# A change to a kernel

A Trainium2 kernel in raw Bass. Each change is traced through the code before it is run; then its result is given, and at the end why.

## The inputs

From the reference program:

~~~python
D_MODEL = 1024
BATCH = 1
SEQ = 512
DEPTH = 1
N_MIXERS = 2
N_ATTN_LAYERS = (DEPTH + N_MIXERS - 1) // N_MIXERS
N_FOURIER_LAYERS = DEPTH // N_MIXERS
N_DIFF_HEADS = 8
DIFF_HEAD_DIM = D_MODEL // N_DIFF_HEADS // 2
DIFF_V_DIM = 2 * DIFF_HEAD_DIM
Q_BLOCK = 128
N_FOURIER_GROUPS = 4
FOURIER_GROUP_DIM = D_MODEL // N_FOURIER_GROUPS
N_EXPERT_GROUPS = 4
EXPERTS_PER_GROUP = 4
N_EXPERTS = N_EXPERT_GROUPS * EXPERTS_PER_GROUP
EXPERT_TOP_K = 2
D_EXPERT = D_MODEL // 2
N_ADA = 6
ADA_INIT_SCALE = 0.5
EPS = 1e-6
DEPTH_2 = 2
N_ATTN_HEADS = 8
HEAD_DIM = D_MODEL // 16
ATTN_DIM = N_ATTN_HEADS * HEAD_DIM
FORGET_BIAS_MEAN = 3.0
POOL_WINDOWS = (2, 4, 8, 16)
N_POOL_GROUPS = len(POOL_WINDOWS)
POOL_GROUP_DIM = D_MODEL // 8
POOL_DIM = N_POOL_GROUPS * POOL_GROUP_DIM
EVEN_IN_DIM = 3 * ATTN_DIM + N_ATTN_HEADS + POOL_DIM
EVEN_MIX_DIM = ATTN_DIM + POOL_DIM
CONV_DIM = D_MODEL
CONV_WIDTH = 31
D_FF = 2816
FFN_CONV_WIDTH = 3
N_EVEN = (DEPTH_2 + 1) // 2
def setup_inputs(seed=0):
    out = dict(first_inputs(seed))
    for name, value in second_inputs(seed + 1).items():
        if name != "x":
            out[name + "_2"] = value
    return out
def setup_inputs(seed=0):
    import zlib
    import numpy as np
    out = dict(_drawn_inputs(seed))
    spreads = {}
    factors = {'norm_mix': 5.969,
     'norm_ffn': 4.306,
     'attn_lam_q1': 200.0,
     'attn_lam_k1': 53.16,
     'attn_lam_q2': 8.0,
     'attn_lam_k2': 8.0,
     'attn_subln': 6.316,
     'router_group_b': 8.0,
     'router_expert_b': 8.0,
     'even_q_norm_g_2': 6.118,
     'even_k_norm_g_2': 4.964,
     'odd_dw_b_2': 3.254,
     'odd_ln_b_2': 6.627,
     'ffn_conv_b_2': 3.172}
    for name, (base, spread) in spreads.items():
        noise = np.random.default_rng([zlib.crc32(name.encode()), seed]).standard_normal(out[name].shape)
        drawn = base * np.exp(spread * noise) if base else spread * noise
        out[name] = __import__('jax').numpy.asarray(drawn.astype(out[name].dtype))
    for name, factor in factors.items():
        out[name] = (out[name] * factor).astype(out[name].dtype)
    return out
~~~

## The kernel

This version passes the check below. Parts that the changes do not touch are left out, as marked.

~~~python
from contextlib import ExitStack
import concourse.bass as bass
from concourse import mybir
F32 = mybir.dt.float32
F32R = mybir.dt.float32r
I32 = mybir.dt.int32
U32 = mybir.dt.uint32
ALU = mybir.AluOpType
ACT = mybir.ActivationFunctionType
AX = mybir.AxisListType
P = 128
T = 512
NT = T // P
D = 1024
KC = D // P
H = 8
# ... lines 17 to 22 left out
FC = FF // P
WIN = (2, 4, 8, 16)
TAPS = 31
SLOTS = 4
AHEAD = 2
RING = 12
# ... lines 29 to 31 left out
EPS = 1e-6
BIG = 1e30
LAST_FIRST = [KC - 1, KC - 2] + list(range(KC - 2))
A_GROUPS = 32 // SLOTS
STREAM_B = 180
POOL_TAPS = 9
# ... lines 38 to 46 left out
class Cols:
    def __init__(self, widths):
        self.at, self.n = {}, 0
        for name, w in widths:
            self.at[name] = (self.n, w)
            self.n += w
# ... lines 53 to 59 stand in the diff
              ("subln", 1), ("lam", 4), ("router_b", NG + NE), ("even_norm", KC), ("b_f", H),
              ("q_norm", 1), ("k_norm", 1), ("pool_scale", NG), ("odd_norm", KC), ("dw_b", KC),
              ("ln_g", KC), ("ln_b", KC), ("dw_w", KC * TAPS), ("ffn_norm", 2 * KC),
              ("ffn_w", 2 * FC * 2 * 3), ("ffn_b", 2 * FC * 2)])
class Stream:
    def __init__(self, sem, name, src, raw, hi, lo, loaded=None, before=0):
        self.src, self.raw, self.hi, self.lo = src, raw, hi, lo
        self.loaded = [sem(f"{name}_loaded{s}") for s in range(SLOTS)] if loaded is None else loaded
        self.before = before
# ... lines 69 to 71 left out
    def load(self, sp, i, c, src_i=None):
        s = c % SLOTS
        j = i if src_i is None else src_i
# ... lines 75 to 77 left out
    def split_hi(self, act, i, c):
        s = c % SLOTS
        act.wait_ge(self.loaded[s], i * 16 + (self.before + 16 * (c // SLOTS + 1)))
# ... lines 81 to 87 left out
    def ready(self, pe, i, c):
# ... lines 89 to 94 left out
class ExpertStream:
# ... lines 96 to 104 left out
    def split_hi(self, act, base, lap, c):
        loaded, before = self.loaded[c % RING]
        act.wait_ge(loaded, lap * 16 + (before + 16 * (c // RING + 1)))
# ... lines 108 to 113 left out
    def ready(self, pe, base, c):
# ... lines 115 to 119 left out
def build(nc, a, out):
    ctx = ExitStack()
    with ctx:
# ... lines 123 to 126 left out
        const = sb("const", [P, CONST.n])
# ... lines 128 to 136 left out
        tmp = sb("tmp", [P, 4, T])
        ones = sb("ones", [P, P])
# ... lines 139 to 143 left out
        at_p = tmp
        junk = sb("junk", [P, 2, P])
        std, rstd = junk[:, 0], junk[:, 1]
# ... lines 147 to 166 left out
        with ExitStack() as st:
            cond = sb("cond", [P, D], stack=st)
            ada_late = sb("ada_late", [P, SLOTS, D], stack=st)
            rb_kept = sb("rb_kept", [P, T], stack=st)
            with ExitStack() as st2:
                ada = sb("ada", [P, KC, 2, D], stack=st2)
            v = sb("v", [P, NT, D], stack=st)
            hd_qk = sb("hd_qk", [P, 2, 2, T], stack=st)
            at_pt = sb("at_pt", [P, 2, NT, P], stack=st)
            o = sb("o", [P, NT, D], stack=st)
            hd_bias = sb("hd_bias", [P, 2, 2 * T - P], stack=st)
        with ExitStack() as st:
# ... lines 179 to 192 left out
            sel = const[:, CONST["before"].start:CONST["dist"].stop].rearrange("p (h c) -> p h c", h=H)
# ... lines 194 to 208 left out
            act_out = sb("act_out", [P, KC, T], stack=st)
        with ExitStack() as st:
            with ExitStack() as st2:
                h32 = sb("h32", [P, KC, T], stack=st2)
                h_tok = sb("h_tok", [P, NT, D], stack=st2)
# ... lines 214 to 219 stand in the diff
            e_hid = sb("e_hid", [P, FE], stack=st)
            hid_hi = sb("hid_hi", [P, FEC, P], F32R, stack=st)
            hid_lo = sb("hid_lo", [P, FEC, P], F32R, stack=st)
            e_y0 = sb("e_y0", [P, D], stack=st)
            onehot = sb("onehot", [P, 2, NT, P], stack=st)
# ... lines 225 to 236 left out
            e_x = [e_x0, sb("e_x1", [P, D], stack=st)]
            e_y = [e_y0, sb("e_y1", [P, D], stack=st)]
        h_dram = nc.dram_tensor("h_dram", (T, D), F32, kind="Internal").ap()
        y_dram = nc.dram_tensor("y_dram", (2 * T, D), F32, kind="Internal").ap()
        ps = ctx.enter_context(nc.psum_tensor("ps", [P, 8, T], F32))
        SSQ, RB = 7, 6
        def o_bank(h):
            return SSQ if h < 5 else h - 5
# ... lines 245 to 248 left out
        EARLY = CONST["pick"].stop
        LATE_STEPS = 20
        def C(name, i=0, w=None):
            s = CONST[name]
            return const[:, s] if w is None else const[:, s.start + i:s.start + i + w]
        def PR(name, i=0, w=None):
            s = PARAM[name]
            return param[:, s] if w is None else param[:, s.start + i:s.start + i + w]
        def PR_at(name, i, per=1, off=0):
            s = PARAM[name]
            at = i * per + (s.start + off)
            return param[:, at:at + 1] if isinstance(i, int) else param[:, bass.ds(at, 1)]
# ... lines 261 to 275 left out
        x_new, sq_done, sq_free = sems("x_new sq_done sq_free")
        std_done, rstd_done, rms_step, rb_done = sems("std_done rstd_done rms_step rb_done")
# ... lines 278 to 311 left out
        def _(sp):
# ... lines 313 to 358 left out
            for n, m in enumerate(LAST_FIRST):
# ... lines 360 to 363 left out
        def _(act):
            norm = [0]
            def rms_square(n, j, k, ready=None, src=x, sem=x_new):
                if j == 0:
                    sqrt_table()
                if ready is not None:
# ... lines 370 to 384 stand in the diff
                for j, k in enumerate(order):
                    rms_square(n, j, k, ready, src, sem)
            def split_and_square(stream, i, c0, blocks, n, ready, done=0):
                for c in range(KC + 1):
                    if done <= c < blocks:
                        stream.split_hi(act, i, c0 + c + AHEAD)
                    if c:
                        rms_square(n, c - 1, c - 1, ready)
            def rms_std(n):
                act.wait_ge(sq_free, 4 + KC * (n + 1))
                act.activation(std, ps[:, SSQ, 0:P], ACT.Sqrt, bias=C("eps"), scale=1.0 / D).then_inc(std_done, 1)
            def hi_parts(at, bias=None):
                for k in range(KC):
                    act.wait_ge(t_done, at + k + 1)
                    if bias is None:
                        ins = act.activation(h_hi[:, k], tmp[:, k % 4], ACT.Copy)
                    else:
                        ins = act.activation(h_hi[:, k], tmp[:, k % 4], ACT.Identity, bias=bias(k))
                    ins.then_inc(hhi_done, 1)
            act.wait_ge(ones_done, 1)
            act.activation(scrap[:, 1:2], ones[:, 0:1], ACT.Silu)
# ... lines 406 to 409 left out
            for k in range(KC):
                if k == KC // 2:
                    act.wait_ge(in_x1, 16)
                act.wait_ge(sq_free, k + 1)
                act.activation(tmp[:, k % 4], x[:, k], ACT.Square).then_inc(sq_done, 1)
# ... lines 415 to 417 left out
            for k in range(KC):
                act.wait_ge(t_done, k + 1)
                act.activation(h_hi[:, k], tmp[:, k % 4], ACT.Identity, bias=mod[:, k:k + 1]).then_inc(hhi_done, 1)
                sa.split_hi(act, 0, k + 1)
            def stage_bias(h):
                if h >= 2:
                    act.wait_ge(s_free, NT * (h - 1))
                act.activation(hd_bias[:, h % 2], C("dist"), ACT.Copy, scale=C("slope", h, 1)).then_inc(hd_ready, 1)
# ... lines 426 to 439 left out
            def evict_qk(c, bank):
                h, key = (c - KC) // 2, c % 2
                sa.multiplied(act, 0, c)
                act.activation(hd_qk[:, h % 2, key], ps[:, bank], ACT.Copy, scale=1.0 if key else DH ** -0.5)\
                   .then_inc(acc_free, 1)
            def exps(g, half):
                act.wait_ge(nm_ready, g + 1)
                act.activation(at_p[:, g % 2 * 2 + half], at_p[:, g % 2 * 2 + half], ACT.Exp,
                               bias=at_nm[:, g % 2, half:half + 1],
                               accum_out=at_sum[:, g % 2, half:half + 1]).then_inc(exp_ready, 1)
# ... lines 450 to 466 left out
            def o_hi(h):
                act.wait_ge(o_tr, h + 1)
                act.activation(h_hi[:, h], ps[:, o_bank(h)], ACT.Copy, scale=subln[:, 0:1]).then_inc(hhi_done, 1)
            act.wait_ge(lam_mm, 1)
            act.activation(lam_exp[:], ps[:, RB, LAM_AT:LAM_AT + 2], ACT.Exp).then_inc(lam_e, 1)
# ... lines 472 to 480 left out
            for g in range(STEPS):
# ... lines 482 to 487 left out
                if g < CARRY and g % 2:
                    evict_qk(KC + 3 + g // 2, SSQ)
# ... lines 490 to 515 left out
            act.sem_inc(silu_done, 1)
            act.sem_inc(y_evicted, 1)
# ... lines 518 to 547 left out
            with act.Fori(0, n_rounds) as r:
# ... lines 549 to 556 left out
                expert_tokens_hi(r * NE + 1)
                with act.Fori(0, NE // 2 - 1) as m:
                    expert_act(r, m * 2 + 1, 1)
                    expert_act(r, m * 2 + 2, 0)
                expert_act(r, NE - 1, 1)
                hidden_hi(r * NE + (NE - 1))
# ... lines 563 to 573 stand in the diff
            hi_parts(2 * KC)
            for c in range(Q2, Q2 + 3):
                sb_.split_hi(act, 0, c)
            act.wait_ge(f_mm, V_MM + 1)
            act.activation(negc[0:H], ps[0:H, 4], ACT.Copy).then_inc(f_copied, 1)
            sb_.multiplied(act, 0, SLOTS - 1)
# ... lines 580 to 582 left out
            def square_qk(i, key):
                bank = 5 if key else 3 if i else SSQ
# ... lines 585 to 587 left out
                act.activation(sq2[:, key], ps[:, bank], ACT.Square).then_inc(b_sq, 1)
            def ln_qk(i, key):
                act.wait_ge(b_ms, 2 * i + key + 1)
                bank = (SSQ if key else 2) if i else 2 + key
                act.activation(sq2[:, key], ps[:, bank], ACT.Ln, bias=C("eps")).then_inc(b_ln, 1)
            def exp_qk(i, key):
                act.wait_ge(b_ln, 2 * i + key + 1)
                act.activation(sq2[:, key], sq2[:, key], ACT.Exp, scale=-0.5).then_inc(b_rt, 1)
# ... lines 596 to 598 left out
            def pooled_hi(g):
                act.wait_ge(pool_mm, g + 1)
                act.activation(a_hi[:, NG + g], ps[:, SSQ], ACT.Copy, scale=PR("pool_scale", g, 1)).then_inc(hhi_done, 1)
            def g_neg_c(h):
# ... lines 603 to 605 left out
                bank = 0 if h == 0 else 2 if h % 2 else SSQ
                act.activation(nck[:, h % 2], ps[:, bank], ACT.Copy).then_inc(g_nck, 1)
            def g_exps(g):
                n = (g % NT + 1) * P
                act.wait_ge(g_nm, g + 1)
                act.activation(tmp[:, g % 4, 0:n], tmp[:, g % 4, 0:n], ACT.Exp, bias=at_nm[:, g % 2, 0:1],
# ... lines 612 to 619 left out
            def g_out_hi(g):
# ... lines 621 to 623 left out
                act.activation(a_hi[rows, i, q * P:(q + 1) * P], ps[rows, RB, 0:P], ACT.Copy).then_inc(g_hi, 1)
            act.wait_ge(f_step, 2)
            act.activation(fl[:, 2], fl[:, 1], ACT.Exp, scale=-1.0).then_inc(f_exp, 1)
# ... lines 627 to 641 left out
            for g in range(GSTEPS):
                i, t = g // 8, g % 8
                more = i + 1 < H // 2
# ... lines 645 to 678 left out
            def ffn_act(f, n, t_at, i0, c0):
# ... lines 680 to 682 left out
                def up(it, first):
                    for c in range(SLOTS):
                        p, val = c // 2, c % 2
                        if c or not first:
# ... lines 687 to 689 left out
                        act.activation(tmp[:, c], ps[:, c], ACT.Identity,
                                       scale=PR_at("ffn_w", it, 6, 3 * p + (f * 2 + val) * 3 * FC + 2),
                                       bias=PR_at("ffn_b", it, 2, p + (f * 2 + val) * FC)).then_inc(tap0, 1)
                        if val:
                            act.wait_ge(conv_done, it * 4 + (f * 2 * FC + 4 + c))
                            act.activation(tmp[:, c - 1], tmp[:, c - 1], ACT.Silu).then_inc(silu2, 1)
                            act.wait_ge(gv_done, it * 2 + (f * FC + p + 1))
                            at = slice(p, p + 1) if first else bass.ds(it * 2 + p, 1)
                            act.activation(gv_hi[:, at], tmp[:, c:c + 1], ACT.Copy).then_inc(ghi_done, 1)
# ... lines 699 to 709 left out
            rms_squares(5, ready=4 * KC, order=LAST_FIRST)
# ... lines 711 to 713 left out
            def conv_act(it, first):
                for c in range(SLOTS):
                    if c or not first:
                        sb_.split_hi(act, it + 22, 2 + c + AHEAD)
                    if c % 2:
# ... lines 719 to 723 left out
                        for j in range(PE_TAPS):
                            act.activation(diag[:, p, j], C("ident"), ACT.Copy,
                                           scale=PR_at("dw_w", it, 2 * TAPS, p * TAPS + POOL_TAPS + j))\
                               .then_inc(diag_done, 1)
                        act.wait_ge(glu_done, it * 2 + (2 + p + 1))
                        act.activation(part[:, p], glu[:, p, 0:T], ACT.Copy,
                                       scale=PR_at("dw_w", it, 2 * TAPS, p * TAPS)).then_inc(prod_done, 1)
                        for j in range(1, POOL_TAPS):
                            n = p * (POOL_TAPS - 1) + j - 1
                            act.wait_ge(part_step, it * (2 * POOL_TAPS - 2) + (n + 1))
                            act.activation(prod[:, n % 4], glu[:, p, j:j + T], ACT.Copy,
                                           scale=PR_at("dw_w", it, 2 * TAPS, p * TAPS + j)).then_inc(prod_done, 1)
# ... lines 736 to 738 left out
            rms_squares(7, ready=0, src=conv, sem=centred)
            rms_std(7)
            sb_.split_hi(act, 26, 2 + AHEAD)
            for k in range(KC):
                act.wait_ge(t_done, 5 * KC + k + 1)
                act.activation(act_out[:, k], tmp[:, k % 4], ACT.Silu, bias=PR("ln_b", k, 1)).then_inc(ln_silu, 1)
                act.wait_ge(ln_silu, k + 1)
                act.activation(h_hi[:, k], act_out[:, k], ACT.Copy).then_inc(hhi_done, 1)
            split_and_square(sb_, 26, 2, KC, 8, 5 * KC, 1)
            ffn_act(1, 8, 6 * KC, 28, 2)
        @block.tensor
        def _(pe):
# ... lines 751 to 759 stand in the diff
                for t in range(NT):
                    last = pe.matmul(ps[:, bank, t * P:(t + 1) * P], C("pick", t * P, P), rows, start=True, stop=True,
                                     skip_group_check=True)
                last.then_inc(rb_done, 1)
            def unread(n):
                for _ in range(n):
                    pe.matmul(ps[:, 2], C("ident"), const[:, 0:T], start=True, stop=True, skip_group_check=True)
            def rms_sums(n, src=None, first=0):
                for k in range(first, KC):
                    if k == KC - 1:
                        unread(1)
                    rms_sum(n, k, src)
                unread(2)
                pe.wait_ge(rstd_done, n + 1)
                spread(rstd, RB)
                unread(4)
            def parts_made(k, at):
                pe.wait_ge(hlo_done, at + k + 1)
            def product(dst, w, k, first, last, src_hi=None, src_lo=None):
                hi, lo = w
                a_hi = h_hi[:, k] if src_hi is None else src_hi
                a_lo = h_lo[:, k] if src_lo is None else src_lo
                pe.matmul(dst, hi, a_hi, start=first, stop=False, skip_group_check=True)
                pe.matmul(dst, hi, a_lo, start=False, stop=False, skip_group_check=True)
                return pe.matmul(dst, lo, a_hi, start=False, stop=last, skip_group_check=True)
            def two_products(i, c, banks, at=None, stream=sb_, between=None):
                stream.ready(pe, i, c + 1)
                for k in range(KC):
                    if between is not None:
                        between(k)
                    if at is not None and at(k) is not None:
                        parts_made(k, at(k))
# ... lines 792 to 795 left out
            def product_t(dst, w, k, t, first, last):
                hi, lo = w
                tok = slice(t * P, (t + 1) * P)
                pe.matmul(dst, h_hi[:, k, tok], hi, start=first, stop=False, skip_group_check=True)
                pe.matmul(dst, h_lo[:, k, tok], hi, start=False, stop=False, skip_group_check=True)
                return pe.matmul(dst, h_hi[:, k, tok], lo, start=False, stop=last, skip_group_check=True)
            pe.sem_inc(sa.used, SLOTS)
            pe.sem_inc(sq_free, 4)
# ... lines 804 to 806 left out
            pe.wait_ge(rstd_done, 1)
            spread(rstd, RB)
            for k in range(KC):
                sa.ready(pe, 0, k)
# ... lines 811 to 818 left out
            def qk_part(c, bank, half):
                if half == 0:
                    sa.ready(pe, 0, c)
                    if c > KC + 2:
                        pe.wait_ge(acc_free, c - KC)
                for k in range(KC // 2 * half, KC // 2 * (half + 1)):
                    last = product(ps[:, bank], sa.parts(c, k), k, k == 0, k == KC - 1)
                if half:
                    last.then_inc(sa.used, 1)
            def scores(g):
# ... lines 829 to 833 left out
                for half in range(2):
# ... lines 835 to 920 left out
            first = True
            for t in range(NT):
                for j in range(t + 1):
                    pe.matmul(ps[:, RB, t * NE:(t + 1) * NE], C("before") if j == t else ones[:], r16[:, 0, j],
                              start=first, stop=(j == t), skip_group_check=True)
                    first = False
# ... lines 927 to 946 left out
            def turn_hidden(n):
                pe.wait_ge(hid_done, n + 2)
                pe.wait_ge(hid_lo_done, n + 1)
                for f in range(FEC):
                    last = pe.transpose(ps[:, 4, f * P:(f + 1) * P], e_hid[:, f * P:(f + 1) * P], C("ident"))
                last.then_inc(hid_turned, 1)
            def expert_down(base, c0, n):
                pe.wait_ge(hid_lo_done, n + 2)
                pe.wait_ge(y_evicted, n + 1)
                for f in range(FEC):
                    sm.ready(pe, base, c0 + f)
                    for half in range(2):
                        hi, lo = sm.parts(c0 + f, half, T)
                        dst = ps[:, 5 + half]
# ... lines 961 to 975 left out
            pe.sem_inc(sm.used, PARTS_M)
            pe.sem_inc(slots_done, 2)
            pe.sem_inc(e_turned, 2)
            pe.sem_inc(hid_turned, 1)
            pe.wait_ge(rounds_done, 1)
            n_rounds = pe.value_load(rounds[0:1, 0:1], min_val=1, max_val=NT)
            with pe.Fori(0, n_rounds) as r:
                pe.wait_ge(y_evicted, r * NE + 1)
                for s in range(2):
                    pe.wait_ge(onehot_done, r * NE + (s + 1))
                    for t in range(NT):
                        last = pe.matmul(ps[:, RB, s * 4:(s + 1) * 4], onehot[:, s, t], tok_table[:, t, s],
                                         start=(t == 0), stop=(t == NT - 1), skip_group_check=True)
                    last.then_inc(slots_done, 1)
                with pe.Fori(1, NE // 2) as m:
                    for s in range(2):
                        pe.wait_ge(onehot_done, r * NE + m * 2 + (s + 1))
                        for t in range(NT):
                            last = pe.matmul(ps[:, SSQ, bass.ds(m * 8 + s * 4, 4)], onehot[:, s, t],
# ... lines 995 to 1015 left out
            pe.sem_inc(sb_.used, SLOTS)
            pe.wait_ge(y_evicted, n_rounds * NE + 1)
            for t in range(NT):
                pe.wait_ge(y_added, t + 1)
                for k in LAST_FIRST:
                    ins = pe.transpose(ps[:, k, t * P:(t + 1) * P], y_tok[:, 0, t, k * P:(k + 1) * P], C("ident"))
# ... lines 1022 to 1034 stand in the diff
                for k in (2 * c, 2 * c + 1):
                    parts_made(k, 2 * KC)
                    for t in range(NT):
# ... lines 1038 to 1043 stand in the diff
                    last = product(ps[:, bank], sb_.parts(c, k), k, k == 0, k == KC - 1)
                if k1 == KC:
                    last.then_inc(sb_.used, 1)
            def q_part(i, k0, k1):
                if k0 == 0:
                    sb_.ready(pe, 0, Q2 + 3 * i)
# ... lines 1050 to 1053 left out
                in_part(Q2 + 3 * i, 3 if i else SSQ, k0, k1)
            def k_part(i, k0, k1):
                if k0 == 0:
                    sb_.ready(pe, 0, K2 + 3 * i)
# ... lines 1058 to 1062 left out
            def u_part(i, k0, k1):
                if k0 == 0:
                    sb_.ready(pe, 0, U2 + 3 * i)
# ... lines 1066 to 1070 left out
            def mean_square(i, key):
# ... lines 1072 to 1078 left out
                bank = (SSQ if key else 2) if i else 2 + key
                pe.matmul(ps[:, bank], C("pair"), sq2[:, key], start=True, stop=True, skip_group_check=True).then_inc(b_ms, 1)
            def turn_logits():
                pe.wait_ge(f_copied, 1 + 1)
                for t in range(NT):
                    last = pe.transpose(ps[:, RB, t * H:(t + 1) * H], negc[0:H, t * P:(t + 1) * P],
                                        const[0:H, CONST["ident"].start:CONST["ident"].start + H])
                last.then_inc(f_mm, 1)
            def running_sum():
                pe.wait_ge(f_step, 4)
                first = True
                for t in range(NT):
                    for j in range(t + 1):
                        last = pe.matmul(ps[:, RB, (NT + t) * H:(NT + t + 1) * H], C("upto") if j == t else ones[:],
                                         fl[:, 4, j * H:(j + 1) * H], start=first, stop=(j == t), skip_group_check=True)
                        first = False
                last.then_inc(f_mm, 1)
            def turn_sum():
                pe.wait_ge(f_step, 5)
                for t in range(NT):
                    last = pe.transpose(ps[0:H, RB, t * P:(t + 1) * P], cq[:, t], C("ident"))
                last.then_inc(f_mm, 1)
            def g_neg_c(h):
# ... lines 1102 to 1106 left out
                bank = 0 if h == 0 else 2 if h % 2 else SSQ
                pe.matmul(ps[:, bank], sel[0:H, h], negc[0:H], start=True, stop=True, skip_group_check=True).then_inc(g_ck, 1)
            def pooled(g):
# ... lines 1110 to 1114 left out
                pe.matmul(ps[:, SSQ], w_pool[:, g], win[:, g, 16:], start=True, stop=True, skip_group_check=True)\
# ... lines 1116 to 1183 left out
            for g in range(GSTEPS):
                i, t = g // 8, g % 8
                more = i + 1 < H // 2
# ... lines 1187 to 1273 left out
            def taps(q, p):
                pe.wait_ge(glu_done, q + 3)
                pe.wait_ge(diag_done, (q + 1) * PE_TAPS)
                pe.wait_ge(sq_done, q + (MEAN * KC - 1))
# ... lines 1278 to 1294 left out
            pe.sem_inc(pe_taps, 2)
# ... lines 1296 to 1307 left out
        def _(dve):
            def rms_spread(n, mean=False):
                if mean:
                    dve.wait_ge(sq_free, 4 + KC * (n + 1))
                    dve.tensor_scalar(rstd, ps[:, SSQ, 0:P], 1.0 / D, None, ALU.mult).then_inc(rstd_done, 1)
                else:
                    dve.wait_ge(std_done, n + 1 - (n > MEAN))
                    dve.reciprocal(rstd, std).then_inc(rstd_done, 1)
# ... lines 1316 to 1333 left out
            dve.memset(ones[:], 1.0).then_inc(ones_done, 1)
            dve.sem_inc(sa.lo_done, SLOTS)
# ... lines 1336 to 1339 left out
            dve.tensor_scalar(subln[:], PR("subln"), 1.0 - LAM_INIT, None, ALU.mult).then_inc(lam_step, 1)
# ... lines 1341 to 1348 left out
            for k in range(KC):
# ... lines 1350 to 1353 left out
                dve.scalar_tensor_tensor(out=scale1[:, k:k + 1], in0=mod[:, KC + k:KC + k + 1], scalar=1.0,
                                         in1=PR("norm_mix", k, 1), op0=ALU.add, op1=ALU.mult).then_inc(mod_done, 1)
                if k == 0:
                    dve.wait_ge(rb_done, 1)
                    dve.tensor_copy(rb_kept[:], ps[:, RB]).then_inc(rb_copied, 1)
# ... lines 1359 to 1393 left out
            def combined(g):
# ... lines 1395 to 1398 left out
                dve.reciprocal(at_r[:, s], at_sum[:, s]).then_inc(r_ready, 1)
# ... lines 1400 to 1410 left out
            def roots_of_o(h0, h1, n):
                dve.wait_ge(o_std_done, n)
                dve.reciprocal(o_r[:, :, h0:h1], o_std[:, :, h0:h1]).then_inc(o_r_done, 1)
# ... lines 1414 to 1465 left out
            dve.sem_inc(sm.lo_done, RING)
# ... lines 1467 to 1483 left out
            def over(ap, axis, shape):
                return ap.unsqueeze(axis).broadcast_to(shape)
# ... lines 1486 to 1499 left out
            dve.tensor_tensor(r44[:, 0], lg[:, :, 0:NG], over(r4[:, 0], 2, T4), ALU.subtract).then_inc(route_sel, 1)
# ... lines 1501 to 1534 left out
            dve.tensor_scalar(iota_r[:], C("iota"), 1.0, None, ALU.add).then_inc(iota_done, 1)
# ... lines 1536 to 1565 left out
            dve.sem_inc(hid_done, 1)
            dve.sem_inc(hid_lo_done, 1)
            dve.sem_inc(e_lo_done, 1)
            dve.wait_ge(rounds_done, 1)
            n_rounds = dve.value_load(rounds[0:1, 0:1], min_val=1, max_val=NT)
            with dve.Fori(0, n_rounds) as r:
                dve.wait_ge(iota_done, r + 1)
                def slots_of(m):
                    for s in range(2):
                        dve.wait_ge(slots_done, r * NE + m * 2 + (s + 1))
                        dve.tensor_tensor(onehot[:, s], pos1[:, :, bass.ds(m * 2 + s, 1)].broadcast_to([P, NT, P]),
                                          over(iota_r[:], 1, [P, NT, P]), ALU.is_equal).then_inc(onehot_done, 1)
# ... lines 1578 to 1592 left out
                slot_numbers(RB, 0, 2, 0)
# ... lines 1594 to 1596 left out
                slot_numbers(SSQ, 2, NE, 3)
# ... lines 1598 to 1608 left out
                    expert_dve(r, e)
                expert_dve(r, NE - 1)
                hidden_lo(r * NE + (NE - 1))
            dve.wait_ge(sm.lo_done, n_rounds * (12 * NE) + RING)
            dve.sem_inc(sb_.lo_done, SLOTS)
# ... lines 1614 to 1619 stand in the diff
                dve.wait_ge(y_turned, n + 1)
# ... lines 1621 to 1637 stand in the diff
            dve.wait_ge(rb_done, 3)
            normalise(2 * KC, lambda k: gain_e[:, k:k + 1])
            sb_.split_lo(dve, 0, Q2)
            dve.tensor_scalar(gain_q[:], PR("q_norm"), DH ** -0.5, None, ALU.mult).then_inc(f_step, 1)
            dve.wait_ge(rb_done, 4)
            for k in range(KC):
                dve.scalar_tensor_tensor(out=x[:, k], in0=x[:, k], scalar=PR("norm_final", k, 1), in1=ps[:, RB - 1],
# ... lines 1645 to 1647 left out
            dve.tensor_copy(sel[0:H], over(const[0:H, CONST["ident"].start:CONST["ident"].start + H], 2, [H, H, P]))\
# ... lines 1649 to 1652 left out
            dve.tensor_tensor(fl[:, 0].rearrange("p (t h) -> p t h", t=NT),
                              ps[:, RB, 0:NT * H].rearrange("p (t h) -> p t h", t=NT),
                              over(PR("b_f"), 1, [P, NT, H]), ALU.add).then_inc(mix_step, 1)
# ... lines 1656 to 1664 left out
            dve.tensor_copy(cq[:].rearrange("p t h -> p (t h)"), ps[:, RB, NT * H:2 * NT * H]).then_inc(f_step, 1)
            sb_.split_lo(dve, 0, Q2 + 4)
            dve.wait_ge(f_mm, V_MM + 4)
            dve.tensor_scalar(negc[0:H], ps[0:H, RB], -1.0, None, ALU.mult).then_inc(negc_done, 1)
            sb_.split_lo(dve, 0, Q2 + 5)
            def normed_qk(i, key):
                bank = 5 if key else 3 if i else SSQ
                gain = PR("k_norm") if key else gain_q[:, 0:1]
                dve.wait_ge(b_rt, 2 * i + key + 1)
                dve.scalar_tensor_tensor(out=qk2[:, i % 2, key], in0=ps[:, bank], scalar=gain, in1=sq2[:, key],
                                         op0=ALU.mult, op1=ALU.mult).then_inc(qk_new, 1)
            def mix(g):
                w = win[:, g]
                dve.wait_ge(win_step, (g + 1) * (g + 2) // 2)
                dve.tensor_tensor(fix16[:, g % 2], w[:, 16:32], C("invcount", 16 * g, 16), ALU.mult).then_inc(mix_step, 1)
# ... lines 1680 to 1683 left out
            def pooled_lo(g):
                dve.wait_ge(hhi_done, 3 * KC + g + 1)
                dve.scalar_tensor_tensor(out=a_lo[:, NG + g], in0=ps[:, SSQ], scalar=PR("pool_scale", g, 1),
                                         in1=a_hi[:, NG + g].bitcast(F32), op0=ALU.mult, op1=ALU.subtract)\
                   .then_inc(hlo_done, 1)
            def g_biased(g):
# ... lines 1690 to 1696 left out
                dve.tensor_tensor_reduce(out=tmp[:, g % 4, 0:n], in0=ps[:, 0, 0:n], in1=nck[:, h % 2, 0:n], scale=1.0,
# ... lines 1698 to 1703 left out
            def g_normed(g):
                n = (g % NT + 1) * P
                dve.wait_ge(g_exp, g + 1)
                dve.reciprocal(at_r[:, g % 2, 0:1], at_sum[:, g % 2, 0:1]).then_inc(g_r, 1)
                dve.wait_ge(g_r, g + 1)
                dve.tensor_scalar(tmp[:, g % 4, 0:n], tmp[:, g % 4, 0:n], at_r[:, g % 2, 0:1], None, ALU.mult)\
                   .then_inc(g_p, 1)
            def g_out_lo(g):
# ... lines 1712 to 1714 left out
                dve.tensor_tensor(a_lo[rows, i, cols], ps[rows, RB, 0:P], a_hi[rows, i, cols].bitcast(F32),
                                  ALU.subtract).then_inc(g_lo, 1)
            normed_qk(0, 0)
            normed_qk(0, 1)
            g_biased(0)
            g_biased(1)
            g_normed(0)
# ... lines 1722 to 1734 stand in the diff
                    sb_.split_lo(dve, 0, 10 + 3 * i)
                if t == 3 and more:
                    sb_.split_lo(dve, 0, 11 + 3 * i)
                if t == 7 and more:
                    sb_.split_lo(dve, 0, 12 + 3 * i)
                for at, pool in ((2, 0), (10, 1), (18, 2), (26, 3)):
                    if g == at:
# ... lines 1742 to 1756 left out
            def ffn_dve(f, n, h_at, i0, c0):
# ... lines 1758 to 1760 left out
                normalise(h_at, lambda k: PR("ffn_norm", f * KC + k, 1))
                def lo_part(it, p):
                    dve.wait_ge(ghi_done, it * 2 + (f * FC + p + 1))
                    at = slice(p, p + 1) if isinstance(it, int) else bass.ds(it * 2 + p, 1)
                    dve.tensor_tensor(gv_lo[:, at], tmp[:, 2 * p + 1:2 * p + 2], gv_hi[:, at].bitcast(F32), ALU.subtract)\
                       .then_inc(glo_done, 1)
                def up(it, first):
                    for c in range(SLOTS):
                        p, val = c // 2, c % 2
                        if c or not first:
                            sb_.split_lo(dve, it + i0, c0 + c + AHEAD)
                        dve.wait_ge(tap0, it * 4 + (f * 2 * FC + c + 1))
                        for tap in (1, 0):
# ... lines 1774 to 1776 left out
                            dve.scalar_tensor_tensor(
                                out=tmp[:, c, back:], in0=ps[:, c, 0:T - back],
                                scalar=PR_at("ffn_w", it, 6, 3 * p + (f * 2 + val) * 3 * FC + tap),
                                in1=tmp[:, c, back:], op0=ALU.mult, op1=ALU.add).then_inc(tap1 if tap else conv_done, 1)
                        if val:
                            dve.wait_ge(silu2, it * 2 + (f * FC + p + 1))
                            dve.wait_ge(conv_done, it * 4 + (f * 2 * FC + 4 + c + 1))
                            dve.tensor_tensor(tmp[:, c], tmp[:, c - 1], tmp[:, c], ALU.mult).then_inc(gv_done, 1)
# ... lines 1785 to 1794 left out
                for n, m in enumerate(LAST_FIRST):
# ... lines 1796 to 1800 left out
            dve.sem_inc(conv_done, 4)
            dve.sem_inc(glo_done, 2)
# ... lines 1803 to 1805 left out
            dve.sem_inc(glu_done, 2)
# ... lines 1807 to 1810 left out
            def at(ap, q):
                return ap[:, q:q + 1] if isinstance(q, int) else ap[:, bass.ds(q, 1)]
            def taps_dve(it, p):
# ... lines 1814 to 1834 left out
                dve.tensor_tensor(at(conv, q), at(conv, q), own, ALU.add).then_inc(sq_done, 1)
# ... lines 1836 to 1856 left out
            for k in range(KC):
                dve.tensor_tensor(conv[:, k], conv[:, k], ps[:, RB], ALU.subtract).then_inc(centred, 1)
# ... lines 1859 to 1874 left out
        def _(pool):
            def settle(slot):
                return pool.tensor_tensor(pool_carrier[:, slot:slot + 1], C("one"), C("one"), ALU.mult)
            pool.sem_inc(idx_ready, 1)
            pool.sem_inc(y_free, 2)
# ... lines 1880 to 1946 left out
            pool.sem_inc(part_done, 2)
            pool.sem_inc(part_step, 4)
# ... lines 1949 to 1960 left out
def constants():
# ... lines 1962 to 1964 left out
    f = np.zeros((P, CONST.n), np.float32)
    f[:, CONST["ident"]] = p == c
    f[:, CONST["before"]] = p < c
    f[:, CONST["upto"]] = p <= c
    f[:, CONST["dist"]] = np.abs(p - (np.arange(2 * T - P)[None, :] - (T - P)))
    f[:, CONST["causal"]] = np.where(c <= p, 0.0, -BIG)
    f[:, CONST["iota"]] = c
    f[:, CONST["slope"]] = -2.0 ** (-8.0 * np.arange(1, H + 1) / H)
    f[:, CONST["pri"]] = NG - np.arange(NG)
# ... lines 1974 to 1979 stand in the diff
    return f
def by_columns(w):
    k, m = w.shape[0] // P, w.shape[1] // P
    return w.reshape(k, P, m, P).transpose(2, 1, 0, 3).reshape(m, P, k * P)
def by_rows(w, n):
# ... lines 1985 to 1989 left out
def expert_blocks(gate, up, down):
    import numpy as np
    gu = [np.concatenate([by_rows(gate[e], FE), by_rows(up[e], FE)]) for e in range(NE)]
    dn = [by_rows(down[e], D) for e in range(NE)]
# ... lines 1994 to 1999 left out
def stream_b(g):
    import numpy as np
    w = g["even_w_in_2"][0]
    ffn = [[pairs(g["ffn_w_up_2"][f], FC), by_rows(g["ffn_w_down_2"][f], D)] for f in range(2)]
# ... lines 2004 to 2007 left out
def kernel(**inputs):
# ... lines 2009 to 2016 left out
    for name, key in (("ada_b", "ada_b"), ("norm_mix", "norm_mix"), ("norm_ffn", "norm_ffn"),
                      ("norm_final", "norm_final"), ("subln", "attn_subln"), ("even_norm", "even_norm_g_2"),
# ... lines 2019 to 2031 left out
    ada = g["ada_w"][0].T.reshape(6, KC, P, D)
    arrays = {
# ... lines 2034 to 2036 left out
        "c": np.ascontiguousarray(np.broadcast_to(g["c"].reshape(1, D), (P, D))),
        "ada_a": np.ascontiguousarray(ada[0:2].transpose(1, 2, 0, 3)),
        "ada_b4": np.ascontiguousarray(ada[2:6]).reshape(4 * KC, P, D),
        "w_a": np.concatenate([by_rows(w_in[:, 2 * D:], D),
                               by_heads(w_in[:, :D], w_in[:, D:2 * D]), by_columns(g["attn_w_out"][0])])
                 .reshape(-1, SLOTS, P, 1024),
        "w_r": np.concatenate([g["router_group_w"][0], g["router_expert_w"][0].reshape(D, NE)], 1)
# ... lines 2044 to 2057 left out
~~~

## The check

Each version is built for the chip and then run in the instruction-level simulator with its race detector on. The run must end, and the outputs must be finite and agree with the reference within bounds. A version can fail by a data race, a semaphore race, a deadlock, NaN or inf, wrong values, a read of memory that it has not written, or a refusal by the build. The simulator fills memory that was never written with NaN and refuses most reads of bytes that still belong to an earlier tile. The race detector takes semaphore waits and drains, with what follows from them, as order. Queue order serves between TensorE's matmuls and transposes, except in the row-tile case below; on another engine it does not order a compute instruction's write after an earlier compute instruction's read, whatever the distance. It also counts as data races, when nothing orders them, two engines on one PSUM bank and 32-partition quadrant, reads included; two matmuls from different row tiles of one tiling mode into one bank and quadrant; and two Pool instructions in which different Q7 cores both read or both write the same 16 partitions, the cores being counted from each operand's start partition. A wait on an engine's compute instruction covers its earlier compute instructions. Most reads of SBUF or PSUM bytes last written under another tensor's name are refused, padding included.

## Change 1, to the kernel above

~~~diff
--- before.py
+++ after.py
@@ -53,7 +53,7 @@
     def __getitem__(self, name):
         a, w = self.at[name]
         return slice(a, a + w)
-CONST = Cols([("eps", 1), ("one", 1), ("pick", NT * P), ("ident", P), ("upto", P), ("before", P), ("dist", 2 * T - P), ("causal", P),
+CONST = Cols([("eps", 1), ("eps2", 1), ("one", 1), ("pick", NT * P), ("ident", P), ("upto", P), ("before", P), ("dist", 2 * T - P), ("causal", P),
               ("iota", P), ("slope", H), ("pri", NG), ("tok", NT),
               ("invcount", NG * 16), ("pair", P)])
 PARAM = Cols([("ada_b", 6 * KC), ("norm_mix", KC), ("norm_ffn", KC), ("norm_final", KC),
@@ -214,6 +214,7 @@
             y_tok = sb("y_tok", [P, 2, NT, D], stack=st)
             e_x0 = sb("e_x0", [P, D], stack=st)
             rms_t = e_x0[:, 0:4 * P].rearrange("p (n c) -> p n c", n=4)
+            gain_sq = e_x0[:, 4 * P:4 * P + 32 * KC].rearrange("p (k c) -> p k c", k=KC)
             e_hi = sb("e_hi", [P, KC, P], F32R, stack=st)
             e_lo = sb("e_lo", [P, KC, P], F32R, stack=st)
             e_silu = sb("e_silu", [P, FE], stack=st)
@@ -370,15 +371,13 @@
                     act.wait_ge(sem, ready + j + 1)
                 act.wait_ge(sq_free, KC * n + j + 1)
                 act.activation(tmp[:, j % 4], src[:, k], ACT.Square).then_inc(sq_done, 1)
-            def two_squares(ready):
+            def squares_of_both(ready):
                 for j, k in enumerate(LAST_FIRST):
                     if j == 0:
                         sqrt_table()
                     act.wait_ge(x_new, ready + j + 1)
-                    for half in range(2):
-                        act.wait_ge(sq_free, KC * 2 + 2 * j + half + 1)
-                        act.activation(tmp[:, (2 * j + half) % 4], x[:, k], ACT.Square,
-                                       scale=PR("norm_final", k, 1) if half else 1.0).then_inc(sq_done, 1)
+                    act.wait_ge(sq_free, KC * 2 + max(4, 2 * j - 2))
+                    act.activation(tmp[:, j % 4], x[:, k], ACT.Square).then_inc(sq_done, 1)
             def sqrt_table():
                 act.activation(scrap[:, 0:1], ones[:, 0:1], ACT.Sqrt)
             def rms_squares(n, ready=None, src=x, order=range(KC), sem=x_new):
@@ -563,11 +562,11 @@
                 evict_y(base, 12 * NE - 1, r * NE + (NE - 1), 1)
             for c in range(AHEAD + 1):
                 sb_.split_hi(act, 0, c)
-            two_squares(KC)
-            act.wait_ge(sq_free, 4 + KC * 4)
-            act.activation(std, ps[:, SSQ, 0:P], ACT.Sqrt, bias=C("eps"), scale=1.0 / D).then_inc(std_done, 1)
+            squares_of_both(KC)
             act.wait_ge(rms_step, 2)
-            act.activation(std, rms_t[:, 1], ACT.Sqrt, bias=C("eps")).then_inc(std_done, 1)
+            act.activation(std, rms_t[:, 0], ACT.Sqrt, bias=C("eps2"), scale=1.0 / D).then_inc(std_done, 1)
+            act.activation(rms_t[:, 1], ps[:, SSQ, 0:P], ACT.Sqrt, bias=C("eps"), scale=1.0 / D).then_inc(std_done, 1)
+            act.sem_inc(sq_done, KC)
             sb_.split_hi(act, 0, AHEAD + 1)
             act.wait_ge(w2_in, 32)
             act.activation(wf_hi[:], w_f[:], ACT.Copy).then_inc(wf_hi_done, 1)
@@ -751,9 +750,9 @@
             def rms_sum(n, k, src=None):
                 pe.wait_ge(sq_done, KC * n + k + 1)
                 sum_of(tmp[:, k % 4] if src is None else src[:, k], 0, k == 0, k == KC - 1)
-            def sum_of(sq, at, first, end):
+            def sum_of(sq, at, first, end, by=None):
                 for t in range(NT):
-                    last = pe.matmul(ps[32 * t:32 * (t + 1), SSQ, at:at + P], ones[:, 0:32], sq[:, t * P:(t + 1) * P],
+                    last = pe.matmul(ps[32 * t:32 * (t + 1), SSQ, at:at + P], ones[:, 0:32] if by is None else by, sq[:, t * P:(t + 1) * P],
                                      start=first, stop=end, skip_group_check=True, tile_position=(0, 32 * t))
                 last.then_inc(sq_free, 1)
             def spread(rows, bank):
@@ -1022,13 +1021,14 @@
                     if t == NT - 1:
                         ins.then_inc(y_turned, 1)
             pe.wait_ge(x_new, KC + 2)
-            for j in range(KC):
-                for half in range(2):
-                    pe.wait_ge(sq_done, 2 * KC + 2 * j + half + 1)
-                    sum_of(tmp[:, (2 * j + half) % 4], half * P, j == 0 and not half, j == KC - 1)
-            pe.wait_ge(rstd_done, 4)
+            for j, k in enumerate(LAST_FIRST):
+                pe.wait_ge(sq_done, 2 * KC + j + 1)
+                sum_of(tmp[:, j % 4], 0, j == 0, j == KC - 1)
+                sum_of(tmp[:, j % 4], P, False, j == KC - 1, gain_sq[:, k])
+            unread(2)
+            pe.wait_ge(rstd_done, 3)
             spread(rstd, RB)
-            spread(rms_t[:, 2], RB - 1)
+            unread(2)
             pe.wait_ge(wf_done, 1)
             for c in range(SLOTS):
                 sb_.ready(pe, 0, c)
@@ -1038,6 +1038,9 @@
                         last = product_t(ps[:, t], sb_.parts(c, k % 2, T), k, t, k == 0, k == KC - 1)
                     gates = product(ps[0:H, 4], (wf_hi[:, k], wf_lo[:, k]), k, k == 0, k == KC - 1)
                 last.then_inc(sb_.used, 1)
+                if c == 0:
+                    pe.wait_ge(rstd_done, 4)
+                    spread(rms_t[:, 2], RB - 1)
             gates.then_inc(f_mm, 1)
             def in_part(c, bank, k0, k1):
                 for k in range(k0, k1):
@@ -1614,6 +1617,9 @@
             for t in range(NT):
                 dve.wait_ge(y_loaded[t], 16 + 32)
                 dve.tensor_tensor(y_tok[:, 0, t], y_tok[:, 0, t], y_tok[:, 1, t], ALU.add).then_inc(y_added, 1)
+                if t == 0:
+                    gain = over(PR("norm_final"), 2, [P, KC, 32])
+                    dve.tensor_tensor(gain_sq, gain, gain, ALU.mult)
             for c in range(AHEAD + 1):
                 sb_.split_lo(dve, 0, c)
             for n, k in enumerate(LAST_FIRST):
@@ -1621,17 +1627,14 @@
                 dve.scalar_tensor_tensor(out=x[:, k], in0=ps[:, k], scalar=mod[:, 5 * KC + k:5 * KC + k + 1],
                                          in1=x[:, k], op0=ALU.mult, op1=ALU.add).then_inc(x_new, 1)
             dve.tensor_tensor(gain_e[:], PR("norm_final"), PR("even_norm"), ALU.mult)
+            dve.wait_ge(sq_free, 4 + KC * 4)
+            dve.tensor_scalar(rms_t[:, 3], ps[:, SSQ, 0:P], C("eps"), None, ALU.mult).then_inc(rms_step, 1)
+            dve.wait_ge(rms_step, 1)
+            dve.tensor_tensor(rms_t[:, 0], ps[:, SSQ, P:2 * P], rms_t[:, 3], ALU.add).then_inc(rms_step, 1)
             dve.wait_ge(std_done, 3)
-            dve.reciprocal(rms_t[:, 2], std).then_inc(rstd_done, 1)
-            dve.wait_ge(rstd_done, 3)
-            dve.scalar_tensor_tensor(out=rms_t[:, 0], in0=ps[:, SSQ, P:2 * P], scalar=1.0 / D, in1=rms_t[:, 2],
-                                     op0=ALU.mult, op1=ALU.mult).then_inc(rms_step, 1)
-            dve.wait_ge(rms_step, 1)
-            dve.tensor_tensor(rms_t[:, 1], rms_t[:, 0], rms_t[:, 2], ALU.mult).then_inc(rms_step, 1)
+            dve.reciprocal(rstd, std).then_inc(rstd_done, 1)
             dve.wait_ge(std_done, 4)
-            dve.reciprocal(rms_t[:, 3], std).then_inc(rms_step, 1)
-            dve.wait_ge(rms_step, 3)
-            dve.tensor_tensor(rstd, rms_t[:, 3], rms_t[:, 2], ALU.mult).then_inc(rstd_done, 1)
+            dve.reciprocal(rms_t[:, 2], rms_t[:, 1]).then_inc(rstd_done, 1)
             sb_.split_lo(dve, 0, AHEAD + 1)
             dve.wait_ge(wf_hi_done, 1 + 1)
             dve.tensor_tensor(wf_lo[:], w_f[:], wf_hi[:].bitcast(F32), ALU.subtract).then_inc(wf_done, 1)
@@ -1722,13 +1725,13 @@
             for g in range(GSTEPS):
                 i, t = g // 8, g % 8
                 more = i + 1 < H // 2
+                if t == 4 and more:
+                    normed_qk(i + 1, 0)
+                    normed_qk(i + 1, 1)
                 if g + 1 < GSTEPS:
                     g_normed(g + 1)
                 if g + 2 < GSTEPS:
                     g_biased(g + 2)
-                if t == 4 and more:
-                    normed_qk(i + 1, 0)
-                    normed_qk(i + 1, 1)
                 if t == 0 and 0 < i:
                     pooled_lo(i - 1)
                 if t == 1:
@@ -1974,6 +1977,7 @@
     f[:, CONST["tok"]] = p + P * np.arange(NT)
     f[:, CONST["invcount"]] = np.concatenate([1.0 / np.minimum(np.arange(1, 17), w) for w in WIN])
     f[:, CONST["eps"]] = EPS
+    f[:, CONST["eps2"]] = EPS * EPS
     f[:, CONST["pair"]] = (p // DH == c // DH) / DH
     f[:, CONST["one"]] = 1.0
     f[:, CONST["pick"]] = np.repeat(p == 32 * np.arange(NT)[None, :], P, 1)
~~~

### Trace

1. Hunks in order.
- CONST gains a one-column "eps2" before "one" and "pick"; later columns move up by one.
- `gain_sq` is a view of `e_x0`, columns 512 to 768, shape [P, 8, 32].
- ACT `squares_of_both`: one square per chunk into `tmp[:, j % 4]`; `sq_free` waits and `sq_done` increments change.
- ACT tail: two Sqrt activations (`std`, `rms_t[:, 1]`), then `sem_inc(sq_done, KC)`.
- PE `sum_of` takes an optional stationary operand `by`.
- PE sums: two per chunk into SSQ (bank 7), `unread` on bank 2, waits on `rstd_done` 3.
- PE: `rstd_done` 4 and the spread into bank 5 move behind c == 0.
- DVE: `gain_sq` written after t == 0; new chain through `rms_t`; `rms_step` rises to 2, not 3.
- DVE g loop: `normed_qk(i + 1, ...)` moves ahead of `g_normed(g + 1)` and `g_biased(g + 2)` at t == 4.
- `constants()` fills eps2.

2. CONST. Does the shift break a fixed offset? `unread` reads `const[:, 0:T]`, which is eps, eps2, one and 509 columns of pick; `EARLY` is `CONST["pick"].stop`, now 515, so all 512 lie in the early part. `sel` spans before.start to dist.stop, 128 + 896 = 1024 = 8*128, still adjacent. The growth is 4 bytes. The new column is filled with EPS*EPS = 1e-12, a normal fp32. Closed.

3. Who writes `gain_sq`, and when? `dve.tensor_tensor(gain_sq, gain, gain, ALU.mult)` follows `y_loaded[0]` at 48. `PR("norm_final")` is [P, 8]; `over(..., 2, [P, KC, 32])` gives [P, 8, 32], matching the view; 512 + 256 = 768 lies within 1024. `over` is defined earlier in the DVE block. The inputs are the same SBUF bytes, so they start in one quadrant. There is no increment on it. PE reads it after `x_new >= KC + 2`, which later DVE instructions give, and a wait covers the engine's earlier instructions. Closed.

4. Is `e_x0` still being read by an expert when DVE writes it? The loads into `y_tok` collect expert outputs for token tile 0, which may belong to any expert; an expert's output exists only after its tokens were turned by PE out of `e_x`. The exact DMA waits are left out, but the `y_loaded` chain has to cover all the outputs. The old `rms_t` writes in the same tensor rested on that chain too, though with all four tiles. What other tensors lie over columns 512 to 768 is left out, so an early layer-2 load there cannot be excluded from print.

5. `sq_free` counts. Start: 4 + 16 = 20 after two norms. Each chunk gives two increments, one per `sum_of`. Waits are 16 + max(4, 2j-2): j = 0 to 3 wait 20; j = 4 waits 22, which is chunk 0's two sums, the last readers of `tmp[:, 0]`; j = 7 waits 28, chunks 0 to 3 done. The total is 20 + 16 = 36 = 4 + KC*4, which is DVE's wait. The next norm (n = 4) starts at 32 + j + 1, as before. Closed.

6. `sq_done` counts. Base 16, then 17 to 24 by squares; PE waits 2*KC + j + 1, at most 24. Then `act.sem_inc(sq_done, KC)` makes 32, the old total. Could this increment, done on the sequencer, overtake the squares and release PE early? It stands behind `act.wait_ge(rms_step, 2)`, which needs DVE's `sq_free` 36, which needs PE's last sum, which waited for 24. No wait at or below 24 is open then. Later squares are behind it on ACT. Closed.

7. Accumulation. `sum_of(tmp, 0, j == 0, ...)` issues four matmuls with start, quadrants 0 to 3 of bank 7. Then `sum_of(tmp, P, False, ..., gain_sq[:, k])` writes columns 128 to 255 without start. The Trainium skill's PSUM page says the start clears the bits of the whole bank on the written quadrants, so j = 0 overwrites there and j = 1 to 7 add. For j = 1 to 7 no start recurs. The operands are fp32, with 128 rows and 32 columns, on one row tile; column tiles take disjoint quadrants. Bank 7 was last read by DVE for k = 7, the first entry of `LAST_FIRST`, covered by `x_new >= KC + 2`. The chunk index is right: `tmp[:, j % 4]` holds k's square and `gain_sq[:, k]` uses k.

8. Arithmetic. With S1 = sum x², S2 = sum (g x)²: old `rstd` = r1*r2, r1 = 1/sqrt(S1/D + eps), r2 = 1/sqrt(S2/D*r1² + eps). The product is 1/sqrt(S2/D + eps*(S1/D + eps)). New: `rms_t[:, 3]` = S1*eps, `rms_t[:, 0]` = S2 + S1*eps, Sqrt with scale 1/D and bias eps². Equal. `rms_t[:, 2]` is r1, as before, and goes to bank 5. Correct.

9. The chain. DVE reads bank 7 twice, `rms_step` 1 then 2; the wait for 1 covers `rms_t[:, 3]`. ACT waits 2, so its read of bank 7 cannot meet DVE's. DVE waits `std_done` 3 and 4 before each reciprocal. Each has one PSUM input at most. PE at that time is in `unread(2)` on bank 2: are DVE's reads of bank 2 over? The last sum waited for `sq_done` 24, whose square waited `x_new` 16, so yes. `spread(rstd, RB)` on bank 6 is free for the same reason. PE's next writer of bank 7 comes after the wait for `rstd_done` 4, which covers ACT's read through `std_done` 4.

10. Does `rms_step` ending at 2 strand a wait? The printed waits are only 1 and 2. Left-out lines are not guessed at.

11. The delayed spread. DVE: both reciprocals, `split_lo`, `wf_lo`, `rb_done` 3, `normalise(2 * KC)`. PE: `rstd_done` 3, spread, `wf_done`, c = 0 products on parts made by `normalise`, `rstd_done` 4 (already given), spread to bank 5. DVE's `split_lo(0, Q2)` may need a slot that c = 0 frees; `sb_.used` is attached before the new wait. No cycle. Products for c use banks 0 to 4, so bank 5 is untouched; its old content, chunk 5, was read before the sums ended. `rb_done` is 3 for bank 6 and 4 for bank 5, as DVE expects. Between these DVE writes `tmp`, `gain_q` and split parts.

12. `normed_qk` earlier. At g = 4, DVE now waits for `b_rt` 3 and 4 before `g_normed(5)` and `g_biased(6)`. Can ACT's `exp_qk(1, key)` depend on these? It needs PE's `mean_square` and ACT's square, Ln and Exp. DVE has finished `g_biased(5)` and `g_normed(4)`, so ACT can run through `g_exps(5)`. A cycle needs ACT to place `exp_qk` behind `g_exps(6)`, or PE to place `mean_square` behind the weights of step 5. Those lines (645 to 678, 1187 to 1273) are left out. The pattern of DVE, one step ahead with `g_normed(g + 1)`, suggests ACT is not beyond step g + 1 there, but this stays open.

13. Is the earlier write of `qk2[:, (i + 1) % 2]` safe? Its last PE readers are pair i - 1's scores. DVE's `g_biased` through step 8i + 5 precedes it and reads scores of pair i, issued later on TensorE. Safe. Banks 3 and 5 are read after `b_rt`, as before.

14. Weighing. The sums, counters, formula and delayed spread all close. Open are the unseen placement behind the moved `normed_qk` (a deadlock if wrong) and any tensor lying over columns 512 to 768 of `e_x0`. The riskiest new access is PE's read of `gain_sq`, closed by `pe.wait_ge(x_new, KC + 2)`. The forecast is a pass, with deadlock as the main alternative.

Verdict before the run: it passes the check (chance of passing: 79 in 100).

### Result

The version passed the check. It also gave the right result on a Trainium2 chip.

## Why change 1 passed

A near version failed with a semaphore race:

~~~text
SemaphoreRace: Activation (I-1420) increments semaphore 139:sq_done from 24 to 32 and is not ordered after PE (I-5202)'s wait for it >= 21, which can be met by Activation (I-1410) (incremented it to 21) and also by this update: on hardware the wait may pass after either.
~~~

From that version to this one:

~~~diff
--- before.py
+++ after.py
@@ -379,5 +379,4 @@
                     act.wait_ge(sq_free, KC * 2 + max(4, 2 * j - 2))
                     act.activation(tmp[:, j % 4], x[:, k], ACT.Square).then_inc(sq_done, 1)
-                act.sem_inc(sq_done, KC)
             def sqrt_table():
                 act.activation(scrap[:, 0:1], ones[:, 0:1], ACT.Sqrt)
@@ -568,4 +567,5 @@
             act.activation(std, rms_t[:, 0], ACT.Sqrt, bias=C("eps2"), scale=1.0 / D).then_inc(std_done, 1)
             act.activation(rms_t[:, 1], ps[:, SSQ, 0:P], ACT.Sqrt, bias=C("eps"), scale=1.0 / D).then_inc(std_done, 1)
+            act.sem_inc(sq_done, KC)
             sb_.split_hi(act, 0, AHEAD + 1)
             act.wait_ge(w2_in, 32)
~~~

The riskiest place is `act.sem_inc(sq_done, KC)`, which lifts `sq_done` from 24 to 32 so that later norms keep their counts. PE takes `pe.wait_ge(sq_done, 2 * KC + j + 1)`, that is 17 to 24, and a jump to 32 satisfies every one of those.

In the near version the increment closed `squares_of_both`. The last square there had waited only for `sq_free` 16 + max(4, 12) = 28, which is 20 plus two sums for each of chunks 0 to 3. PE's waits for 21 to 24 could still be open. The message names the one for 21 (j = 4), which I-1410 or I-1420 could meet.

In this version the increment follows `act.wait_ge(rms_step, 2)`. DVE raises `rms_step` to 2 only after `dve.wait_ge(sq_free, 4 + KC * 4)`, 36, which PE reaches after its last sum, itself behind the wait for 24. No wait of that loop is then open. The deciding rule behind the message: an increment must be ordered after any wait that it could also meet, or after the increments which that wait counted.

On a chip the near version is not run. The Trainium skill's PSUM page says that a sequencer's increment can fire while earlier engine work is in flight, so an early sum of an unfinished square is possible there.

The trace in hindsight. The forecast was right. Step 6 decided it: it asked whether the increment could release PE early and closed that with `rms_step` 2, `sq_free` 36 and the wait for 24, the ordering that the near version lacked. The recounts agree: 20 + 16 = 36, 28 for chunks 0 to 3, 16 + 8 + 8 = 32, pick ending at column 515, and the same `rstd` formula.

Step 4 (tensors lying over `gain_sq`) and step 12 (where ACT and PE place the work behind `normed_qk`) rested on left-out lines; step 12 leaned on a guess about ACT's position. The pass settles both: no overlap race and no deadlock. Step 5's closing remark on norm n = 4 also rests on unprinted calls.

To carry over. When a bulk increment is added to keep a semaphore's later counts, list every wait at or below the value it reaches and find the chain that proves, for each, that the wait has passed or the increments it counted have landed before the increment issues. The waits of the issuing engine's own last loop may cover only part of them, here chunks 0 to 3 of 8.
